# A change to a kernel

A Trainium2 kernel in raw Bass. Each change is traced through the code before it is run; then its result is given, and at the end why.

## The inputs

From the reference program:

~~~python
D_MODEL = 1024
BATCH = 1
SEQ = 256
DEPTH = 1
GRID_W = 64
CTX_LEN = 256
N_MIXERS = 2
A_HEADS = 4
A_DK = 128
A_DV = 256
N_DIR = 2
CHUNK = 64
D_FF = 2816
EPS = 1e-6
A_PROJ = 2 * A_HEADS * A_DK + A_HEADS * A_DV + D_MODEL + 2 * N_DIR * A_HEADS
N_A = sum(1 for i in range(DEPTH) if i % N_MIXERS == 0)
N_B = DEPTH - N_A
DEPTH_2 = 2
N_A_LAYERS = DEPTH_2 // 2
N_B_LAYERS = DEPTH_2 - N_A_LAYERS
N_SUBLAYERS = 3
GLA_HEADS = 4
GLA_DK = D_MODEL // 2 // GLA_HEADS
GLA_DV = D_MODEL // GLA_HEADS
GLA_GATE_RANK = 16
GLA_TAU = 16.0
GLA_CHUNK = 64
MLA_HEADS = 8
QK_NOPE = 128
QK_ROPE = 64
V_HEAD = 128
KV_LORA = 256
Q_LORA = 384
ROPE_THETA = 10000.0
Q_BLOCK = 128
MAX_POS_OFFSET = 1024
_drawn_inputs = setup_inputs
def setup_inputs(seed=0):
    out = dict(first_inputs(seed))
    for name, value in second_inputs(seed + 1).items():
        if name != "x":
            out[name + "_2"] = value
    return out
def setup_inputs(seed=0):
    import zlib
    import numpy as np
    out = dict(_drawn_inputs(seed))
    spreads = {}
    factors = {'g_ffn': 3.145,
     'a_head_gain': 5.197,
     'f_b_conv': 8.0,
     'kv_cond_b_2': 8.0,
     'mla_g_q_2': 3.983}
    for name, (base, spread) in spreads.items():
        noise = np.random.default_rng([zlib.crc32(name.encode()), seed]).standard_normal(out[name].shape)
        drawn = base * np.exp(spread * noise) if base else spread * noise
        out[name] = __import__('jax').numpy.asarray(drawn.astype(out[name].dtype))
    for name, factor in factors.items():
        out[name] = (out[name] * factor).astype(out[name].dtype)
    return out
~~~

## The kernel

This version passes the check below. Parts that the changes do not touch are left out, as marked.

~~~python
import concourse.bass as bass
from concourse import mybir
from contextlib import ExitStack
import numpy as np
D, SEQ, FF = 1024, 256, 2816
P = 128
DT = D // P
FT = FF // P
HEADS, DK, DV, CHUNK = 4, 128, 256, 64
MLA_HEADS, ROPE, Q_LORA = 8, 64, 384
EPS = 1e-6
TILES = 16
CW = TILES * P
# ... lines 14 to 19 left out
N_CHUNKS = C_FFN[-1] + FFN_CHUNKS
EARLY = [C_FFN[1], C_GLA, C_FFN[2], C_FFN[3], C_FFN[4]]
NORMAL = [c for c in range(N_CHUNKS) if c not in EARLY and c - 1 not in EARLY]
STREAM = list(range(N_CHUNKS))
# ... lines 24 to 28 left out
FIRST_MODS = 16
N_UNITS = N_MOD - FIRST_MODS
COND_UNITS = M_COND[0] - FIRST_MODS
RAW_SLOTS, HI_SLOTS = 5, 4
# ... lines 33 to 56 left out
def build(nc, w_stream, m_stream, w_gup, xT, ctxT, c_cols, c_row, c2_row, cols_d, const_d,
          pos_d, out_d):
    f32, f32r, i32 = mybir.dt.float32, mybir.dt.float32r, mybir.dt.int32
    ALU, ACT, AX = mybir.AluOpType, mybir.ActivationFunctionType, mybir.AxisListType
    LN_EXP = "natural_log_exp_and_others"
    ctx = ExitStack()
    with ctx:
# ... lines 64 to 66 left out
        def sem(name):
            if name not in sems:
                sems[name] = ctx.enter_context(nc.semaphore(name))
            return sems[name]
        raw = sb("raw", [P, RAW_SLOTS, CW])
# ... lines 72 to 75 left out
        X = sb("X", [P, 2, D])
        hh = sb("hh", [P, DT, 2, SEQ], f32r)
        hhi, hlo = hh[:, :, 0], hh[:, :, 1]
# ... lines 79 to 108 left out
        mrow = at("mrow", 4, [4, FIRST_MODS * P])
        hid_hi = at("hid_hi", 8, [P, FT, SEQ], f32r)
        hid_lo = at("hid_lo", 8 + FT, [P, FT, SEQ], f32r)
        XF = at("XF", 36, [P, DT, SEQ])
# ... lines 113 to 155 left out
        SQF = at("SQF", 52, [P, DT, SEQ])
# ... lines 157 to 167 left out
        banks = ctx.enter_context(nc.psum_tensor("bank", [P, 8, 512], f32))
        bank = [banks[:, b] for b in range(8)]
# ... lines 170 to 176 left out
        ident, ones = cst("ident"), cst("ones")
        cb2, crow = cst("sel"), cst("madd")
        s_raw = [sem(f"raw_loaded{j}") for j in range(RAW_SLOTS)]
        s_hi, s_lo, s_pe = sem("chunk_rounded"), sem("chunk_rest"), sem("chunk_used")
# ... lines 181 to 184 left out
        def w_hi(c, a, b):
            if c in EARLY or c - 1 in EARLY:
                return whx[:, int(c not in EARLY), a:b]
            return whi[:, hi_slot(c), a:b]
        def hi_free(c):
            if c in EARLY or c - 1 in EARLY:
                n = EARLY.index(c if c in EARLY else c - 1)
                return ((s_pe, C_FFN[0] + FT + 8), (s_pe, C_FFN[1] + FT + 8), (s_st, 3 * HEADS),
                        (s_pe, C_FFN[2] + FT + 8), (s_pv, MLA_HEADS))[n]
            n = NORMAL.index(c) - HI_SLOTS
            return (s_pe, NORMAL[n] + 1) if n >= 0 else None
        def w_lo(c, a, b):
            return wlo[:, c % RAW_SLOTS, a:b]
        units, units_ahead = [0], {}
        THIRD = COND_UNITS + 2
        def unit_slot(u):
            return u % 2 if u < THIRD else (2, 0, 1)[(u - THIRD) % 3]
        def unit_ahead(u):
            return next((v for v in range(u - 1, -1, -1) if unit_slot(v) == unit_slot(u)),
                        COND_UNITS - 1 if u == THIRD else None)
        def unit_loads(u):
# ... lines 206 to 211 stand in the diff
            act.wait_ge(s_raw[c % RAW_SLOTS], 16 * (c // RAW_SLOTS + 1))
            if hi_free(c):
                act.wait_ge(*hi_free(c))
            nc.scalar.activation(w_hi(c, 0, CW), raw[:, c % RAW_SLOTS], ACT.Copy).then_inc(s_hi, 1)
        def dve_split(dve, c):
            if c >= N_CHUNKS:
                return
            units_ahead[c] = units[0]
            dve.wait_ge(s_hi, c + 1)
            nc.vector.tensor_tensor(w_lo(c, 0, CW), raw[:, c % RAW_SLOTS], w_hi(c, 0, CW).bitcast(f32),
                                    ALU.subtract).then_inc(s_lo, 1)
        def mm(out, lhsT, rhs, start):
            return nc.tensor.matmul(out, lhsT, rhs, start=start, stop=True, skip_group_check=True)
        def mm3(out, c, s, rhi, rlo, start):
            wh, wl = w_hi(c, s * P, (s + 1) * P), w_lo(c, s * P, (s + 1) * P)
            mm(out, wh, rhi, start)
            mm(out, wh, rlo, False)
            return mm(out, wl, rhi, False)
        def mm3w(out, c, w, hi, lo, start):
            wh, wl = w_hi(c, w, w + 512), w_lo(c, w, w + 512)
            mm(out, hi, wh, start)
            mm(out, hi, wl, False)
            return mm(out, lo, wh, False)
        def mm3p(out, c, k, hi, lo, start):
            out = out.rearrange("p (c m n) -> p c m n", c=2, m=2)
            wh, wl = [w.rearrange("p c (m k n) -> p c m k n", m=2, k=DT)[:, :, :, k]
                      for w in (whx if c in EARLY else whi[:, hi_slot(c):hi_slot(c) + 2], wlo[:, c % RAW_SLOTS:c % RAW_SLOTS + 2])]
            mm(out, hi, wh, start)
            mm(out, hi, wl, False)
            return mm(out, lo, wh, False)
        def mm2(out, c, s, both, start):
            mm(out, w_hi(c, s * P, (s + 1) * P), both.rearrange("p a n -> p (a n)"), start)
            return mm(out[:, 0:SEQ], w_lo(c, s * P, (s + 1) * P), both[:, 0], False)
        s_h = sem("input_tile_split")
        s_hhi = sem("input_tile_rounded")
        def pe_pair(pe, c, bk, hi=hhi, lo=hlo, last=True, wait=None, between=None):
            pe.wait_ge(s_lo, c + 1)
            for m in range(2):
                if m and between:
                    between()
                for k in range(DT):
                    if m == 0 and wait is not None:
                        pe.wait_ge(s_h, wait + k + 1)
# ... lines 255 to 269 stand in the diff
                for g in range(4):
                    k = k0 + g
                    ins = mm3w(o, c, g * 512, his[n](k), los[n](k), k == 0)
            ins.then_inc(s_pe, 1)
        s_yb = sem("out_group_ready")
        GROUPS = [(t, h) for t in range(2) for h in range(2)]
        def out_bank(t, h):
            return bank[2 * t + h][:]
# ... lines 278 to 282 left out
        def pe_out_chunk(pe, c, k0, hi, lo, first, fourth=None):
            for g in range(2):
                for t, h in GROUPS:
                    if fourth is not None and (t, h, g) == (1, 1, 0):
                        pe.wait_ge(*fourth)
                    ins = mm3w(out_bank(t, h), c, g * D + h * 512, tok(hi, k0 + g, t), tok(lo, k0 + g, t),
# ... lines 289 to 293 left out
        def pe_out_last(pe, c0, k0, hi, lo, order=TAIL, first=lambda: None, second=lambda: None, mid=None):
            for i, n in order:
                t, h = GROUPS[i]
# ... lines 297 to 300 left out
                for g in range(2):
# ... lines 302 to 304 left out
                    ins = mm3w(out_bank(t, h), c0 + n, g * D + h * 512, tok(hi, k, t), tok(lo, k, t), False)
# ... lines 306 to 309 left out
        def pe_out_long(pe, c0, k0, hi, lo, ready=lambda n: None, pre=lambda half: None):
            for i, n in LONG_TAIL:
                t, h = GROUPS[i]
                if (i, n) == (0, n):
                    pe.wait_ge(s_lo, c0 + n + 1)
# ... lines 315 to 317 left out
                for g in range(2):
                    k = k0 + 2 * n + g
                    ins = mm3w(out_bank(t, h), c0 + n, g * D + h * 512, tok(hi, k, t), tok(lo, k, t), False)
# ... lines 321 to 325 left out
        s_sq, s_stat, s_rstd, s_ln = sem("squares"), sem("mean_square"), sem("rstd"), sem("log_mean_square")
        NORMS = [8, 8] + [2] * 4 + [2] + [3]
        N_X1, N_CTX, N_GHEAD, N_KVL, N_QL = 0, 1, 2, 6, 7
        def sq(n):
            return SQF if n < N_KVL else SQL
        def act_squares(act, n, src, wait=None, table=True):
            if table:
                act.preload_act_table_set(LN_EXP)
            for j in range(NORMS[n]):
                if wait is not None:
                    act.wait_ge(*wait(j))
# ... lines 337 to 342 stand in the diff
                pe.wait_ge(s_ln, n)
            for j in range(NORMS[n]):
                pe.wait_ge(s_sq, before + j + 1)
                ins = mm(bank[7][:, (n % 2) * SEQ:(n % 2 + 1) * SEQ], ones, sq(n)[:, j], j == 0)
            ins.then_inc(s_stat, 1)
        def act_rstd(act, n, dim):
            act.wait_ge(s_stat, n + 1)
            if n:
                act.wait_ge(s_rstd, n)
            nc.scalar.activation(lnt[:], bank[7][:, (n % 2) * SEQ:(n % 2 + 1) * SEQ], ACT.Ln, bias=eps[:, 0:1],
                                 scale=1.0 / dim).then_inc(s_ln, 1)
            act.wait_ge(s_ln, n + 1)
# ... lines 355 to 359 left out
        def link(dve, ins):
            vsteps[0] += 1
            ins.then_inc(s_vstep, 1)
            dve.wait_ge(s_vstep, vsteps[0])
# ... lines 364 to 371 left out
        for _name in ("x1", "ctx", "f0", "f1", "gla", "f2", "f3", "kv", "mla", "f4"):
            MODULATED[_name] = _n
            _n += 8 if _name in ("x1", "ctx") else 4 if _name == "kv" else 11
        def dve_modulate(dve, n, A, sh, stage, src, hi=hhi, lo=hlo):
            u0 = U[stage]
            dve.wait_ge(s_rstd, n + 1)
            for j in range(DT + 1):
                if j < DT:
                    if u0 or j >= 3:
                        dve.wait_ge(s_h, u0 + max(j - 2, 0))
                    nc.vector.scalar_tensor_tensor(out=T[:, j % 3], in0=src[:, j], scalar=A(j), in1=rs(n),
                                                   op0=ALU.mult, op1=ALU.mult).then_inc(s_t, 1)
                if j:
                    k = j - 1
                    dve.wait_ge(s_hhi, u0 + k + 1)
# ... lines 387 to 397 stand in the diff
            _n += 4 if _name == "kv" else 8 if _name in ("x1", "ctx", "lstm_y", "gla_y", "mla_y") else 12
        PIECES = ((0, 2), (2, 4), (4, 6), (6, 8))
        def first_ready(name, k):
            return U[name] + k // 2 + 1
        def second_ready(name, k):
            return U[name] + len(PIECES) + k + 1
# ... lines 404 to 425 left out
        def xrow(t, h):
            return X[:, t, h * 512:(h + 1) * 512]
# ... lines 428 to 434 left out
        def pe_pre(pe, pre, t, halves=(0, 1)):
            for half in halves:
                pe.wait_ge(s_xn, 4 * PRES.index(pre) + 2 * t + half + 1)
                for j in range(4 * half, 4 * half + 4):
# ... lines 439 to 442 left out
                    nc.tensor.transpose(turned(t, j), XN[:, j * P:(j + 1) * P], ident).then_inc(s_tpn, 1)
        def pe_turn_out(pe, t):
            for j in range(DT):
                if j % 4 == 0:
                    pe.wait_ge(s_xu, XU["f4"] + 2 * t + j // 4 + 1)
                nc.tensor.transpose(bank[(6, 4)[t] + j // 4][:, (j % 4) * P:(j % 4 + 1) * P],
                                    X[:, t, j * P:(j + 1) * P], ident).then_inc(s_tpn, 1)
# ... lines 450 to 452 left out
        def dve_half(dve, n):
            dve.wait_ge(s_xsq, OTHERS.index(n) + 1)
            nc.vector.tensor_scalar(uu[:, n:n + 1], ss[:, n, 0:1], 1.0 / D, EPS, ALU.mult, ALU.add).then_inc(s_uu, 1)
# ... lines 456 to 458 left out
        def act_row_rstd(act, n, src, wait, out=False, between=None):
# ... lines 460 to 479 left out
        def act_boundary(act, stage):
            pre = NEXT[stage]
            for t in range(2):
# ... lines 483 to 500 left out
                else:
                    act.wait_ge(s_tpn, turned_from(None) + 8 * t + 8)
                    nc.scalar.activation(OUT[:, 4:8, t * P:(t + 1) * P], four(bank[(7, 5)[t]][:]),
                                         ACT.Copy).then_inc(s_fo, 1)
# ... lines 505 to 511 left out
        def act_scaled(act, name, t, tiles):
            m0, _, q = PRE[name]
            p0 = turned_from("f3" if name == "kv" else name)
            act.wait_ge(s_h, U[name] + (2 if name == "kv" else len(PIECES)) * t)
# ... lines 516 to 521 left out
        def dve_scaled(dve, name, tiles):
            m0, _, q = PRE[name]
            dve.wait_ge(s_tpn, turned_from(name) + bank_turned(0, tiles[-1]))
# ... lines 525 to 528 left out
        def dve_first_piece(dve, name, i):
# ... lines 530 to 535 left out
            nc.vector.tensor_copy(part(hhi), TX[:, a:b]).then_inc(s_hhi, 1)
            dve.wait_ge(s_hhi, U[name] + i + 1)
            nc.vector.tensor_tensor(part(hlo), TX[:, a:b], part(hhi).bitcast(f32), ALU.subtract).then_inc(s_h, 1)
# ... lines 539 to 547 left out
        def dve_kv_piece(dve, t, b):
            t0, u0 = MODULATED["kv"] + 2 * t, U["kv"] + 2 * t
# ... lines 550 to 552 left out
            dve.wait_ge(s_hhi, u0 + b + 1)
            nc.vector.tensor_tensor(part(klo), TX[:, 4 * b:4 * b + 4], part(khi).bitcast(f32),
                                    ALU.subtract).then_inc(s_h, 1)
        def dve_second_tiles(dve, name):
            t0, u0 = MODULATED[name] + 3, U[name] + len(PIECES)
            for j in range(DT + 1):
                if j < DT:
                    dve.wait_ge(s_t, t0 + j + 1)
                    nc.vector.tensor_copy(tok(hhi, j, 1), TX[:, j]).then_inc(s_hhi, 1)
                if j:
                    k = j - 1
                    dve.wait_ge(s_hhi, u0 + k + 1)
                    nc.vector.tensor_tensor(tok(hlo, k, 1), TX[:, k], tok(hhi, k, 1).bitcast(f32),
                                            ALU.subtract).then_inc(s_h, 1)
# ... lines 567 to 580 left out
        def dve_update(dve, stage, t, behind=lambda h: None):
            x0 = XU[stage] + (4 if stage == "f0" else 2) * t
            for h in range(2):
                dve.wait_ge(s_tw, twc[0] - 1 + h)
                if stage in PLAIN:
                    nc.vector.tensor_tensor(xrow(t, h), xrow(t, h), TW[:, h], ALU.add).then_inc(s_xu, 1)
                else:
                    n = rn("post", stage, t)
                    dve.wait_ge(s_rr, n + 1)
                    nc.vector.scalar_tensor_tensor(out=xrow(t, h), in0=TW[:, h], scalar=rr[:, n:n + 1],
                                                   in1=xrow(t, h), op0=ALU.mult, op1=ALU.add).then_inc(s_xu, 1)
# ... lines 592 to 636 left out
        def act_gate_row(act, stage, banks):
# ... lines 638 to 641 left out
            for h in range(2):
                nc.scalar.activation(crow[:, h * 512:(h + 1) * 512], bank[banks[h]][:], ACT.Copy).then_inc(s_crow, 1)
# ... lines 644 to 655 left out
        def dve_mod_bias(dve, a, b):
            dve.wait_ge(s_mused, b - FIRST_MODS)
# ... lines 658 to 662 left out
        def dve_gate_coef(dve, stage):
            if stage in PLAIN:
                a = 16 if stage == "lstm" else 40
                dve.wait_ge(s_mused, a + 8 - FIRST_MODS)
                nc.vector.tensor_tensor(mod[:, a:a + 8], mod[:, a:a + 8], cols[:, a:a + 8], ALU.add).then_inc(s_cgo, 1)
# ... lines 668 to 685 left out
        def mcol(a):
            return lambda j: mod[:, a + j:a + j + 1]
# ... lines 688 to 697 left out
        def pe_ffn(pe, f):
            c0, name = C_FFN[f], f"f{f}"
            pe.wait_ge(s_lo, c0 + 2)
            for t in range(2):
                for k in range(DT):
                    pe.wait_ge(s_h, second_ready(name, k) if t else first_ready(name, k))
# ... lines 704 to 720 left out
            for t in range(2, FT):
                pe.wait_ge(s_lo, c0 + t + 1)
# ... lines 723 to 739 left out
            if f == 3:
                pe.wait_ge(s_h, U["kv"] + 4)
            last = FT // 2 - (2 if f > 2 else 3)
            for d in range(last):
                pe.wait_ge(s_lo, c0 + FT + d + 1)
# ... lines 745 to 752 left out
            if f > 2:
                pe.wait_ge(s_lo, c0 + FT + last + 2)
# ... lines 755 to 768 left out
        def act_ffn(act, f, rows=lambda t: None, after=()):
# ... lines 770 to 772 left out
            nc.scalar.activation(TW[:, 0], bank[4][:], ACT.Copy).then_inc(s_ub, 1)
# ... lines 774 to 778 left out
            nc.scalar.activation(TW[:, 1], bank[5][:], ACT.Copy).then_inc(s_ub, 1)
# ... lines 780 to 787 left out
            for t in range(FT):
# ... lines 789 to 791 left out
                else:
# ... lines 793 to 796 left out
                    nc.scalar.activation(GU[:, t % 2], banks[:, b:b + 2, SEQ:], ACT.Copy).then_inc(s_part, 1)
# ... lines 798 to 811 left out
                nc.scalar.activation(hid_hi[:, t], T[:, t % 3], ACT.Copy).then_inc(s_hidhi, 1)
# ... lines 813 to 832 left out
        def dve_ffn(dve, f, after_up=lambda t: None, after=()):
            c0, after = C_FFN[f], dict(after)
            def rest(t):
                dve.wait_ge(s_hidhi, FT * f + t + 1)
                nc.vector.tensor_tensor(hid_lo[:, t], T[:, t % 3], hid_hi[:, t].bitcast(f32),
                                        ALU.subtract).then_inc(s_hid, 1)
            for t in range(FT):
# ... lines 840 to 846 left out
                else:
                    b, (gate, value) = up_pair(t), (GU[:, t % 2, m] for m in range(2))
                    dve.wait_ge(s_part, ADDS * f + t - 1)
                    nc.vector.tensor_tensor(GU[:, t % 2], GU[:, t % 2], banks[:, b:b + 2, 0:SEQ], ALU.add)\
                        .then_inc(s_add, 1)
                    mods(dve, min(UP_UNITS[f][t], 1))
                if f == 0:
# ... lines 854 to 857 left out
                    nc.vector.scalar_tensor_tensor(out=CG[:, 64:256], in0=gate[:, 0:192], scalar=w[0], in1=CG[:, 64:256],
                                                   op0=ALU.mult, op1=ALU.add).then_inc(s_cstep, 1)
                    dve.wait_ge(s_cstep, 2 * t + 2)
                    nc.vector.scalar_tensor_tensor(out=CG[:, 0:192], in0=gate[:, 64:256], scalar=w[2], in1=CG[:, 0:192],
                                                   op0=ALU.mult, op1=ALU.add).then_inc(s_conv, 1)
                if t:
                    rest(t - 1)
                dve.wait_ge(s_silu, FT * f + t + 1)
                if t == 0:
                    dve.wait_ge(s_h, U["kv"] + 4 if f == 3 else U[f"f{f}"] + 12)
# ... lines 868 to 876 left out
            rest(FT - 1)
            for d in range(FT // 2):
                dve_split(dve, c0 + FT + d + 2)
                mods(dve, DOWN_UNITS[f][d])
                if d in after:
                    after[d]()
        s_in = [sem(f"inputs_loaded{j}") for j in range(8)]
        s_gup, s_c2 = sem("gla_gate_weights_loaded"), sem("second_c_loaded")
# ... lines 885 to 890 stand in the diff
        s_eps = sem("eps_set")
        s_qk, s_vb = sem("qk_bank_read"), sem("v_bank_read")
        s_gr = sem("gates_read")
        s_ga, s_gd = sem("gate_exp_ln"), sem("gate_rows")
        s_uT, s_uc = sem("u_columns"), sem("u_columns_read")
        s_os, s_sg = sem("o_bank_read"), sem("o_sigmoid")
        s_s = sem("qk_scores")
        s_arg, s_e = sem("decay_exponents"), sem("decay_weights")
        s_p, s_num, s_rc = sem("weighted_scores"), sem("head_rows"), sem("denominators_inverted")
        s_y0, s_y1, s_yr = sem("first_direction_scaled"), sem("directions_added"), sem("head_rows_rstd")
        s_yn, s_yt = sem("head_rows_normalised"), sem("head_rows_turned")
        s_y = sem("gated_tile")
        EXPS = 6
        def row_bank(t, d):
# ... lines 905 to 934 stand in the diff
                if a >= 3:
                    pe.wait_ge(s_qk, a - 2)
                pe_pair(pe, c + 3 + j, 4 + a % 3, *(((hhi, hlo), (chi, clo))[n]), n == 1)
            keys(0, 0)
            pe.wait_ge(s_lo, c + 3)
            pe.wait_ge(s_ln, 2)
            for n, hi, lo in ((1, hhi, hlo), (0, chi, clo)):
                for k in range(DT):
                    if n == 0:
                        pe.wait_ge(s_h, U["ctx"] + k + 1)
                    ins = mm3(bank[7][:, n * SEQ:(n + 1) * SEQ], c + 2, k, hi[:, k], lo[:, k], k == 0)
# ... lines 946 to 949 left out
            tiles = [(chi, clo, 0), (chi, clo, 1), (hhi, hlo, 0), (hhi, hlo, 1)]
            his = [lambda k, b=b, t=t: b[:, k, t * P:(t + 1) * P] for b, _, t in tiles]
            los = [lambda k, b=b, t=t: b[:, k, t * P:(t + 1) * P] for _, b, t in tiles]
            def values(j):
                pe_wide(pe, c + 5 + j, 4 * (j % 2), [bank[b + 4 * (j // 2)][:] for b in range(4)], his, los)
            pe.wait_ge(s_xc, 4)
# ... lines 956 to 959 left out
            def rows(h):
                if h:
                    pe.wait_ge(s_e, EXPS * h - 1)
                for d in range(2):
                    q = (d * 4 + h) * P
                    ins = mm(bank[2][:, d * SEQ:(d + 1) * SEQ], cst("sel")[0:36, q:q + P], mt[:], True)
                ins.then_inc(s_bc, 1)
            def scores(h):
                if h:
                    pe.wait_ge(s_p, 2 * h)
                for st in range(4):
                    ins = mm(bank[st // 2][:, (st % 2) * SEQ:(st % 2 + 1) * SEQ], K[:, h, st * P:(st + 1) * P],
# ... lines 972 to 996 left out
            def out_chunk(j):
                pe.wait_ge(s_lo, c + 14 + j)
                pe.wait_ge(s_h, U["lstm_y"] + 2 * j + 2)
                if j < 2:
                    pe_out_chunk(pe, c + 13 + j, 2 * j, hhi, hlo, j == 0, None if j else (s_y, 2 * HEADS - 2))
            pe.wait_ge(s_in[5], 16)
# ... lines 1003 to 1005 left out
            for st in range(4):
                ins = nc.tensor.transpose(bank[1][:, st * 36:(st + 1) * 36], ut[:, st * P:(st + 1) * P],
                                          ident[0:36, 0:36])
            for t in range(2):
                ins = nc.tensor.transpose(bank[1][:, (4 + t) * 36:(5 + t) * 36], th[:, t * P:(t + 1) * P],
                                          ident[0:36, 0:36])
# ... lines 1012 to 1040 left out
            out_chunk(1)
            pe.wait_ge(s_y1, 2 * HEADS)
            pe_gate_row(pe, "lstm", (5, 6))
            pe_out_last(pe, c + 15, 4, hhi, hlo, HEAD_TAIL, lambda: out_chunk(2), lambda: out_chunk(3))
        def act_lstm(act):
            c = C_LSTM
            act.wait_ge(s_in[0], 16)
# ... lines 1048 to 1078 stand in the diff
            def values_read(half):
                act.wait_ge(s_pe, c + 7 + 2 * half)
                for b in (1, 3):
                    nc.scalar.activation(V[:, b, 2 * half:2 * half + 2, 0:DV],
                                         bank[b + 4 * half][:].rearrange("p (h v) -> p h v", h=2), ACT.Copy)\
                        .then_inc(s_vb, 1)
            for j in range(9):
# ... lines 1086 to 1106 left out
            def gate_read(j):
                act.wait_ge(s_pe, c + 9 + j + 1)
                nc.scalar.activation(flat(OS[:, 2 * j:2 * j + 2]), bank[3][:], ACT.Copy).then_inc(s_os, 1)
# ... lines 1110 to 1116 left out
            def rows_rstd(h, t):
                u = 2 * h + t
                act.wait_ge(s_y1, u + 1)
                alink(act, nc.scalar.activation(junk[:, t * DV:(t + 1) * DV], YA[:, t], ACT.Square,
# ... lines 1121 to 1124 left out
            def round_head(h):
                for j in (2 * h, 2 * h + 1):
                    act.wait_ge(s_y, j + 1)
                    nc.scalar.activation(hhi[:, j], T[:, j % 4], ACT.Copy).then_inc(s_hhi, 1)
# ... lines 1129 to 1157 left out
            act.preload_act_table_set(LN_EXP)
# ... lines 1159 to 1175 left out
        def dve_lstm(dve):
            c = C_LSTM
            nc.vector.memset(eps[:], EPS)
            nc.vector.memset(c4[:].bitcast(f32), 0.0).then_inc(s_eps, 1)
            nc.vector.memset(gi[:], 0.0)
            nc.vector.memset(ut[:], 0.0)
            nc.vector.memset(mt[:], 0.0)
            nc.vector.memset(th[:], 0.0)
# ... lines 1184 to 1199 stand in the diff
            nc.vector.tensor_tensor(modc[:], pm[:, 1], cols[:, 0:FIRST_MODS], ALU.add)
# ... lines 1201 to 1206 stand in the diff
            for j in range(2):
                dve.wait_ge(s_pe, c + j + 1)
# ... lines 1209 to 1217 stand in the diff
            link(dve, nc.vector.tensor_scalar(g_all[:], bank[7][:], col("b_gate"), None, ALU.add))
            nc.vector.tensor_copy(gi[0:4], g_all[0:4])
            nc.vector.tensor_copy(two(gi[32:36]), two(g_all[32:36])[:, :, ::-1])
            nc.vector.tensor_copy(gf[0:4], g_all[64:68])
            nc.vector.tensor_copy(two(gf[32:36]), two(g_all[96:100])[:, :, ::-1]).then_inc(s_gr, 1)
            mods(dve, 2)
# ... lines 1224 to 1233 left out
            link(dve, nc.vector.scalar_tensor_tensor(out=gf[:], in0=gf[:], scalar=0.0, in1=ga[:], op0=ALU.min,
                                                     op1=ALU.subtract))
            link(dve, nc.vector.tensor_tensor_scan(g_all[0:36], ones[0:36, 0:1].to_broadcast([36, 512]), gf[:], 0.0,
                                                   ALU.mult, ALU.add))
            link(dve, nc.vector.tensor_tensor(gi[:], gi[:], g_all[0:36], ALU.subtract))
            link(dve, nc.vector.tensor_tensor_scan(gf[:], gi[:], gi[:], 0.0, ALU.max, ALU.max))
            nc.vector.tensor_tensor(ga[:], gf[:], g_all[0:36], ALU.add).then_inc(s_gr, 1)
# ... lines 1241 to 1252 left out
            def values_read(half):
                if half == 0:
                    nc.vector.memset(V[:, :, :, DV:], 1.0)
                dve.wait_ge(s_pe, c + 7 + 2 * half)
                for b in (0, 2):
                    nc.vector.tensor_copy(V[:, b, 2 * half:2 * half + 2, 0:DV],
                                          bank[b + 4 * half][:].rearrange("p (h v) -> p h v", h=2)).then_inc(s_vb, 1)
# ... lines 1260 to 1295 left out
            def directions(h, t):
                u = 2 * h + t
                dve.wait_ge(s_y0, u + 1)
                nc.vector.scalar_tensor_tensor(out=YA[:, t], in0=row_bank(t, 1)[:, 0:DV], scalar=den[:, u, 1:2],
                                               in1=YA[:, t], op0=ALU.mult, op1=ALU.add).then_inc(s_y1, 1)
# ... lines 1301 to 1306 left out
            def gated(h):
                dve.wait_ge(s_yt, h + 1)
                dve.wait_ge(s_sg, 1)
                if h >= 2:
                    dve.wait_ge(s_h, U["lstm_y"] + 2 * h - 2)
# ... lines 1312 to 1315 left out
            def rest_head(h):
                for v in range(2):
                    j = 2 * h + v
                    dve.wait_ge(s_hhi, U["lstm_y"] + j + 1)
                    nc.vector.tensor_tensor(hlo[:, j], T[:, j % 4], hhi[:, j].bitcast(f32), ALU.subtract)\
                        .then_inc(s_h, 1)
            dve.wait_ge(s_in[5], 16)
# ... lines 1323 to 1425 left out
        def pe_gla(pe):
            c = C_GLA
            pe.wait_ge(s_lo, c + 2)
            for t in range(2):
                for k in range(DT):
                    pe.wait_ge(s_h, second_ready("gla", k) if t else first_ready("gla", k))
# ... lines 1432 to 1438 left out
            pe.wait_ge(s_lo, c + 3)
# ... lines 1440 to 1474 left out
            def updates(h):
# ... lines 1476 to 1478 left out
                for n in range(3):
                    half = slice(64 * (n % 2), 64 * (n % 2) + 64)
# ... lines 1481 to 1500 left out
            def out_chunk(j):
                pe.wait_ge(s_lo, c + 14 + j)
                pe.wait_ge(s_h, U["gla_y"] + 2 * j + 2)
# ... lines 1504 to 1530 left out
            pe_out_long(pe, c + 14, 2, hhi, hlo, lambda n: pe.wait_ge(s_h, U["gla_y"] + 2 * n + 4),
                        lambda half: pe_pre(pe, "f2", 0, (half,)))
        flat = lambda x: x.rearrange("p a b -> p (a b)")
        def act_gla(act):
# ... lines 1535 to 1539 left out
            nc.scalar.activation(GV[:, 0, 0:512], bank[4][:], ACT.Copy).then_inc(s_gvb, 1)
            act_split(act, c + 3)
            act.wait_ge(s_pe, c + 2)
            nc.scalar.activation(GV[:, 1, 0:512], bank[5][:], ACT.Copy).then_inc(s_gvb, 1)
# ... lines 1544 to 1562 left out
            def keys_read(h):
# ... lines 1564 to 1566 left out
                nc.scalar.activation(flat(kut[h % 2][:]), bank[1][:, 0:SEQ], ACT.Copy).then_inc(s_kut, 1)
# ... lines 1568 to 1573 left out
            def round_head(h):
                for j in (2 * h, 2 * h + 1):
                    act.wait_ge(s_y, 2 * HEADS + j + 1)
                    nc.scalar.activation(hhi[:, j], T[:, j % 2], ACT.Copy).then_inc(s_hhi, 1)
# ... lines 1578 to 1601 left out
        def dve_gla(dve):
# ... lines 1603 to 1652 left out
            def states(h):
# ... lines 1654 to 1657 left out
                for n in range(1, 3):
                    dve.wait_ge(s_st, 3 * h + n)
                    nc.vector.scalar_tensor_tensor(out=ST[h % 2][:, n], in0=ST[h % 2][:, n - 1],
                                                   scalar=eb4[:, 4 * h + n, CHUNK - 1:CHUNK],
                                                   in1=upd(n), op0=ALU.mult, op1=ALU.add).then_inc(s_st, 1)
            def finish_head(h):
                dve.wait_ge(s_rstd, N_GHEAD + h + 1)
                dve.wait_ge(s_r, 4)
                dve.wait_ge(s_h, U["gla_y"] + 2 * h)
# ... lines 1667 to 1673 left out
                for v in range(2):
                    j = 2 * h + v
                    dve.wait_ge(s_hhi, U["gla_y"] + j + 1)
                    nc.vector.tensor_tensor(hlo[:, j], T[:, v], hhi[:, j].bitcast(f32), ALU.subtract)\
                        .then_inc(s_h, 1)
# ... lines 1679 to 1714 left out
        def act_latent(act, l0, n, hi=lhi):
            for j in range(n):
                act.wait_ge(s_lt, l0 + j + 1)
                nc.scalar.activation(hi[:, j], T[:, j], ACT.Copy).then_inc(s_lhi, 1)
        def dve_latent(dve, l0, n, norm, g, srcs, hi=lhi, lo=llo):
# ... lines 1720 to 1723 left out
            for j in range(n):
                dve.wait_ge(s_lhi, l0 + j + 1)
                nc.vector.tensor_tensor(lo[:, j], T[:, j], hi[:, j].bitcast(f32), ALU.subtract).then_inc(s_l, 1)
# ... lines 1727 to 1770 left out
        def pe_kv(pe):
# ... lines 1772 to 1775 left out
            pe.wait_ge(s_h, U["mla"] + 12)
            pe_pair(pe, DQ, 2)
            pe.wait_ge(s_lo, KEYS + 1)
# ... lines 1779 to 1784 left out
            pe.wait_ge(s_lo, DQ_UQ + 1)
# ... lines 1786 to 1798 left out
        def act_kv(act):
# ... lines 1800 to 1805 left out
            for b in (1, 3):
                nc.scalar.activation(flat(KN[:, 2 * b:2 * b + 2]), bank[KEY_BANKS[b]][:], ACT.Copy).then_inc(s_kn, 1)
# ... lines 1808 to 1812 left out
            for t, half, b in VALUE_BANKS[1::2]:
                nc.scalar.activation(VM[:, t, half * 512:(half + 1) * 512], bank[b][:], ACT.Copy).then_inc(s_vm, 1)
        def dve_kv(dve):
# ... lines 1816 to 1836 left out
            for t, half, b in VALUE_BANKS[0::2]:
                nc.vector.tensor_copy(VM[:, t, half * 512:(half + 1) * 512], bank[b][:]).then_inc(s_vm, 1)
        def mla_out(h):
            return halves(QUERY_BANKS[h % 4])[h // 4]
        def pe_mla(pe):
# ... lines 1842 to 1845 left out
            for j, s0, count in ((DQ_UQ, 8, 2), (UQ1, 0, 5), (UQ2, 0, 5)):
                pe.wait_ge(s_lo, j + 1)
# ... lines 1848 to 1877 left out
            def values(h):
                pe.wait_ge(s_ptr, h + 1)
                pe.wait_ge(s_qn, h % 4 + 1)
                if h >= 4:
                    pe.wait_ge(s_h, U["mla_y"] + h - 3)
# ... lines 1883 to 1885 left out
                mm(o[:, P:], v(1), PT[:, h % 2, 2 * P:], False).then_inc(s_pv, 1)
# ... lines 1887 to 1899 left out
            pe.wait_ge(s_lo, c + 1)
            for g in range(2):
                for t, half in GROUPS[2:] + GROUPS[:2]:
                    if g == 0 and (t, half) != (1, 1):
                        pe.wait_ge(s_h, U["mla_y"] + (7 + half if t == 0 else 6))
# ... lines 1905 to 1907 left out
        def act_mla(act):
            c = C_MLA_OUT
            act_split(act, UQ2)
            for b in range(4):
# ... lines 1912 to 1914 left out
                nc.scalar.activation(flat(QN[:, 2 * b:2 * b + 2]), bank[QUERY_BANKS[b]][:], ACT.Copy).then_inc(s_qn, 1)
            def round_head(h):
                act.wait_ge(s_pv, h + 1)
                nc.scalar.activation(hhi[:, h], mla_out(h), ACT.Copy).then_inc(s_hhi, 1)
# ... lines 1919 to 1926 left out
            for h in range(MLA_HEADS):
# ... lines 1928 to 1932 left out
                nc.scalar.activation(PT[:, h % 2], bank[6][:, 0:3 * P], ACT.Copy).then_inc(s_ptr, 1)
# ... lines 1934 to 1942 left out
        def dve_mla(dve):
# ... lines 1944 to 1949 left out
            def softmax(h):
# ... lines 1951 to 1954 left out
                nc.vector.scalar_tensor_tensor(out=s, in0=bank[(5, 4)[h % 2]][:, 0:3 * P], scalar=(P + ROPE) ** -0.5,
                                               in1=cst("amask"), op0=ALU.mult, op1=ALU.add).then_inc(s_scr, 1)
# ... lines 1957 to 1962 left out
            def rest_head(h):
                dve.wait_ge(s_hhi, U["mla_y"] + h + 1)
                nc.vector.tensor_tensor(hlo[:, h], mla_out(h), hhi[:, h].bitcast(f32), ALU.subtract).then_inc(s_h, 1)
# ... lines 1966 to 2031 left out
        def _(sp):
            sp.dma_start(ccol[:], c_cols).then_inc(s_in[0], 16)
            unit = [0]
            def rows(n):
                for u in range(unit[0], min(n, N_UNITS)):
                    if unit_ahead(u) is not None:
                        sp.wait_ge(s_mused, unit_ahead(u) + 1)
                    sp.dma_start(unit_row(u), m_stream[u]).then_inc(s_mod[unit_slot(u)], 16)
                    unit[0] = u + 1
            def chunks(a, b):
# ... lines 2042 to 2048 stand in the diff
                    rows(ahead + (3 if ahead >= COND_UNITS else 2))
# ... lines 2050 to 2058 stand in the diff
            chunks(12, N_CHUNKS)
            rows(N_UNITS)
            for t in range(2):
                for b in range(2):
                    sp.wait_ge(s_fo, 2 * t + 2)
                    sp.dma_start(out_d[:, 4 * b:4 * b + 4, t * P:(t + 1) * P],
                                 OUT[:, 4 * b:4 * b + 4, t * P:(t + 1) * P]).then_inc(s_out, 16)
            sp.wait_ge(s_out, 64)
        @block.gpsimd
        def _(pool):
            pool.wait_ge(s_lo, C_LSTM + 1)
            pool.dma_start(cb[:], c_row.partition_broadcast(P)).then_inc(s_in[4], 16)
# ... lines 2071 to 2078 left out
def _by_output(w):
    return _tiles(w).reshape(P, -1, CW).transpose(1, 0, 2)
def _by_input(w):
    return _tiles(w).transpose(0, 2, 1, 3).reshape(P, -1, CW).transpose(1, 0, 2)
def _wide(w):
    k, m = w.shape
    return w.reshape(k // P, P, m // 512, 512).transpose(1, 2, 0, 3).reshape(P, -1, CW).transpose(1, 0, 2)
def _up_pairs(w):
    k = w.shape[0]
    t = _tiles(w).reshape(P, 2, FT, k // P, P)
    return t.transpose(0, 2, 1, 3, 4).reshape(P, FT, CW).transpose(1, 0, 2)
# ... lines 2090 to 2120 left out
def kernel(**inputs):
# ... lines 2122 to 2157 left out
    w_stream = np.ascontiguousarray(np.concatenate(stream, axis=0))
# ... lines 2159 to 2187 left out
~~~

## The check

Each version is built for the chip and then run in the instruction-level simulator with its race detector on. The run must end, and the outputs must be finite and agree with the reference within bounds. A version can fail by a data race, a semaphore race, a deadlock, NaN or inf, wrong values, a read of memory that it has not written, or a refusal by the build. The simulator fills memory that was never written with NaN and refuses most reads of bytes that still belong to an earlier tile.

## Change 1, to the kernel above

~~~diff
--- before.py
+++ after.py
@@ -206,6 +206,27 @@
             return sum(unit_slot(v) == unit_slot(u) for v in range(u + 1))
         def unit_row(u):
             return cb[:] if unit_slot(u) == 2 else mring[:, unit_slot(u)]
+        HALF = CW // 2
+        s_rawh = {c: sem(f"raw_half_loaded{c}") for c in (0, DT - 1)}
+        s_hih, s_loh = sem("chunk_half_rounded"), sem("chunk_half_rest")
+        def act_first_half(act, c):
+            if c in s_rawh:
+                act.wait_ge(s_rawh[c], 16)
+            else:
+                act.wait_ge(s_raw[c % RAW_SLOTS], 16 * (c // RAW_SLOTS + 1))
+            if hi_free(c):
+                act.wait_ge(*hi_free(c))
+            nc.scalar.activation(w_hi(c, 0, HALF), raw[:, c % RAW_SLOTS, 0:HALF], ACT.Copy).then_inc(s_hih, 1)
+        def act_second_half(act, c):
+            act.wait_ge(s_raw[c % RAW_SLOTS], 16 * (c // RAW_SLOTS + 1))
+            nc.scalar.activation(w_hi(c, HALF, CW), raw[:, c % RAW_SLOTS, HALF:], ACT.Copy).then_inc(s_hi, 1)
+        def dve_halves(dve, c):
+            units_ahead[c] = units[0]
+            for half, (rounded, rest) in enumerate(((s_hih, s_loh), (s_hi, s_lo))):
+                a = half * HALF
+                dve.wait_ge(rounded, c + 1)
+                nc.vector.tensor_tensor(w_lo(c, a, a + HALF), raw[:, c % RAW_SLOTS, a:a + HALF],
+                                        w_hi(c, a, a + HALF).bitcast(f32), ALU.subtract).then_inc(rest, 1)
         def act_split(act, c):
             if c >= N_CHUNKS:
                 return
@@ -255,15 +276,28 @@
                     ins = mm3(bank[bk][:, m * SEQ:(m + 1) * SEQ], c, m * DT + k, hi[:, k], lo[:, k], k == 0)
             if last:
                 ins.then_inc(s_pe, 1)
-        def pe_first_chunks(pe, u0, parts):
-            for k in range(DT):
-                pe.wait_ge(s_h, u0 + k + 1)
-                for c, b, tiles in parts:
-                    for m in range(tiles):
-                        ins = mm3(b[:, m * SEQ:(m + 1) * SEQ], c, m * DT + k, hhi[:, k], hlo[:, k],
-                                  k == 0 and m == 0)
-                    if k == DT - 1:
-                        ins.then_inc(s_pe, 1)
+        def pe_first_chunks(pe, u0, c):
+            def high(k, n):
+                for m in range(2):
+                    w = w_hi(c + n, (m * DT + k) * P, (m * DT + k + 1) * P)
+                    mm(bank[4 + n][:, m * SEQ:(m + 1) * SEQ], w, hhi[:, k], k == 0 and m == 0)
+                    mm(bank[4 + n][:, m * SEQ:(m + 1) * SEQ], w, hlo[:, k], False)
+            pe.wait_ge(s_hi, c + 1)
+            for k in range(DT + 2):
+                if k < DT:
+                    pe.wait_ge(s_h, u0 + k + 1)
+                    high(k, 0)
+                if k == 2:
+                    pe.wait_ge(s_hi, c + 2)
+                if k >= 2:
+                    high(k - 2, 1)
+            for n in range(2):
+                pe.wait_ge(s_lo, c + n + 1)
+                for k in range(DT):
+                    for m in range(2):
+                        ins = mm(bank[4 + n][:, m * SEQ:(m + 1) * SEQ],
+                                 w_lo(c + n, (m * DT + k) * P, (m * DT + k + 1) * P), hhi[:, k], False)
+                ins.then_inc(s_pe, 1)
         def pe_wide(pe, c, k0, outs, his, los):
             pe.wait_ge(s_lo, c + 1)
             for n, o in enumerate(outs):
@@ -337,6 +371,22 @@
                 if n and j == 0:
                     act.wait_ge(s_stat, n)
                 nc.scalar.activation(sq(n)[:, j], src(j), ACT.Square).then_inc(s_sq, 1)
+        s_pair = sem("squares_paired")
+        def act_first_squares(act):
+            act.wait_ge(s_in[3], 16)
+            for j in range(0, DT, 4):
+                nc.scalar.activation(SQF[:, j:j + 4], XF[:, j:j + 4], ACT.Square).then_inc(s_sq, 4)
+        def dve_first_pairs(dve):
+            for j in (0, 4):
+                dve.wait_ge(s_sq, j + 4)
+                ins = nc.vector.tensor_tensor(SQF[:, j:j + 2], SQF[:, j:j + 2], SQF[:, j + 2:j + 4], ALU.add)
+            link(dve, ins)
+            nc.vector.tensor_tensor(SQF[:, 0:2], SQF[:, 0:2], SQF[:, 4:6], ALU.add).then_inc(s_pair, 1)
+        def pe_first_stat(pe):
+            pe.wait_ge(s_pair, 1)
+            for j in range(2):
+                ins = mm(bank[7][:, 0:SEQ], ones, SQF[:, j], j == 0)
+            ins.then_inc(s_stat, 1)
         def pe_stat(pe, n):
             before = sum(NORMS[:n])
             if n:
@@ -387,11 +437,12 @@
                     nc.vector.scalar_tensor_tensor(out=lo[:, k], in0=T[:, k % 3], scalar=sh(k),
                                                    in1=hi[:, k].bitcast(f32), op0=ALU.add,
                                                    op1=ALU.subtract).then_inc(s_h, 1)
-        def act_modulate(act, sh, stage, hi=hhi):
+        def act_modulate(act, sh, stage, hi=hhi, between=lambda j: None):
             t0 = MODULATED[stage]
             for j in range(DT):
                 act.wait_ge(s_t, t0 + j + 1)
                 nc.scalar.activation(hi[:, j], T[:, j % 3], ACT.Identity, bias=sh(j)).then_inc(s_hhi, 1)
+                between(j)
         U, _n = {}, 0
         for _name in ("x1", "ctx", "lstm_y", "f0", "f1", "gla", "gla_y", "f2", "f3", "kv", "mla", "mla_y", "f4"):
             U[_name] = _n
@@ -885,6 +936,7 @@
         s_out = sem("output_stored")
         s_bc = sem("decay_rows_broadcast")
         s_scol, s_c4h, s_c4 = sem("c_silu"), sem("c_rounded"), sem("c_split")
+        s_mg, s_mrow2 = sem("first_mods_group"), sem("last_mods_rows")
         s_mrow, s_mT, s_mm0 = sem("first_mods_rows"), sem("first_mods_columns"), sem("first_mods_read")
         s_xt, s_xc = sem("x_tokens_transposed"), sem("x_tokens_copied")
         s_cb = sem("c_rows_silu")
@@ -905,30 +957,42 @@
             return bank[4 + 2 * t + d]
         def turned_bank(h):
             return bank[3 if h < HEADS - 1 else 4]
+        X_BANKS = (4, 5, 6, 0)
         def pe_lstm(pe):
             c = C_LSTM
+            def turn_x(n):
+                t, h = GROUPS[n]
+                for j in range(4):
+                    ins = nc.tensor.transpose(bank[X_BANKS[n]][:, j * P:(j + 1) * P],
+                                              XF[:, 4 * h + j, t * P:(t + 1) * P], ident)
+                ins.then_inc(s_xt, 1)
             pe.wait_ge(s_c4, 1)
             for k in range(DT):
                 if k == 4:
                     pe.wait_ge(s_in[6], 16)
-                    pe_stat(pe, N_X1)
-                pe.wait_ge(s_lo, k + 1)
+                    pe.wait_ge(s_in[3], 16)
+                    for n in range(3):
+                        turn_x(n)
+                    pe_first_stat(pe)
                 for g in range(4):
+                    if g % 2 == 0:
+                        pe.wait_ge((s_loh, s_lo)[g // 2], k + 1)
                     mm(bank[g][:], c4[:, k], w_hi(k, g * 512, (g + 1) * 512), k == 0)
                     ins = mm(bank[g][:], c4[:, k], w_lo(k, g * 512, (g + 1) * 512), False)
+                    if k == DT - 1 and g < 3:
+                        ins.then_inc(s_mg, 1)
                 ins.then_inc(s_pe, 1)
-            pe.wait_ge(s_mrow, 4)
-            for m in range(FIRST_MODS):
-                ins = nc.tensor.transpose(bank[4][:, 4 * m:4 * m + 4], mrow[:, m * P:(m + 1) * P], ident[0:4, 0:4])
+            pe.wait_ge(s_ln, 1)
+            for g in range(4):
+                pe.wait_ge((s_mrow, s_mrow2)[g // 2], g % 2 + 1)
+                for m in range(4 * g, 4 * g + 4):
+                    ins = nc.tensor.transpose(bank[7][:, SEQ + 4 * m:SEQ + 4 * m + 4], mrow[:, m * P:(m + 1) * P],
+                                              ident[0:4, 0:4])
             ins.then_inc(s_mT, 1)
-            for t in range(2):
-                for j in range(DT):
-                    ins = nc.tensor.transpose(out_bank(t, j // 4)[:, (j % 4) * P:(j % 4 + 1) * P],
-                                              XF[:, j, t * P:(t + 1) * P], ident)
-            ins.then_inc(s_xt, 1)
+            turn_x(3)
+            pe.wait_ge(s_xc, 3)
+            pe_first_chunks(pe, U["x1"], c)
             pe.wait_ge(s_mm0, 1)
-            pe.wait_ge(s_lo, c + 2)
-            pe_first_chunks(pe, U["x1"], [(c, bank[4], 2), (c + 1, bank[5], 2)])
             pe_stat(pe, N_CTX)
             def keys(j, n):
                 a = 2 + 2 * j + n
@@ -1048,31 +1112,37 @@
             nc.scalar.activation(scol[:], ccol[:], ACT.Silu).then_inc(s_scol, 1)
             act.wait_ge(s_scol, 1)
             act.wait_ge(s_eps, 1)
+            act.preload_act_table_set(LN_EXP)
             for n in range(2):
                 nc.scalar.activation(c4[:, :, 2 * n:2 * n + 1], scol[:, :, n:n + 1], ACT.Copy).then_inc(s_c4h, 1)
+            def halves_of(j):
+                act_first_half(act, j)
+                act_second_half(act, j)
+            def x_tokens(n):
+                act.wait_ge(s_xt, n + 1)
+                t, h = GROUPS[n]
+                nc.scalar.activation(xrow(t, h), bank[X_BANKS[n]][:], ACT.Copy).then_inc(s_xc, 1)
             for j in range(4):
-                act_split(act, j)
-            act_squares(act, N_X1, lambda j: XF[:, j], lambda j: (s_in[3], 16), False)
-            act_split(act, 4)
-            act_split(act, 5)
-            act_split(act, 6)
-            act_split(act, 7)
-            act_split(act, c)
-            act_split(act, c + 1)
-            act.wait_ge(s_pe, 8)
-            for g in range(2):
-                nc.scalar.activation(mrow[:, g * 512:(g + 1) * 512], bank[g][0:4], ACT.Copy).then_inc(s_mrow, 1)
-            act.preload_act_table_set(LN_EXP)
+                halves_of(j)
+            act_first_squares(act)
+            x_tokens(0)
+            halves_of(4)
+            x_tokens(1)
+            for j in range(5, 8):
+                halves_of(j)
             act_rstd(act, N_X1, D)
-            act_modulate(act, mcol(0), "x1")
+            act_first_half(act, c)
+            for g in (2, 3):
+                act.wait_ge(*((s_mg, 3) if g == 2 else (s_pe, DT)))
+                nc.scalar.activation(mrow[:, g * 512:(g + 1) * 512], bank[g][0:4], ACT.Copy).then_inc(s_mrow2, 1)
+            act_second_half(act, c)
+            act_modulate(act, mcol(0), "x1", between=lambda j: act_split(act, c + 1) if j == 0 else None)
             act_split(act, c + 2)
             act_squares(act, N_CTX, lambda j: XC[:, j], lambda j: (s_in[2], 16), False)
             act_split(act, c + 3)
             act_rstd(act, N_CTX, D)
             act_modulate(act, lambda j: modc[:, j:j + 1], "ctx", chi)
-            act.wait_ge(s_xt, 1)
-            for t in range(2):
-                nc.scalar.activation(xrow(t, 1), out_bank(t, 1), ACT.Copy).then_inc(s_xc, 1)
+            x_tokens(3)
             act.wait_ge(s_in[4], 16)
             nc.scalar.activation(cb[:], cb[:], ACT.Silu).then_inc(s_cb, 1)
             act.preload_act_table_set(LN_EXP)
@@ -1184,16 +1254,19 @@
             dve.wait_ge(s_c4h, 2)
             nc.vector.tensor_tensor(c4[:, :, 1:4:2], scol[:], c4[:, :, 0:4:2].bitcast(f32), ALU.subtract)\
                 .then_inc(s_c4, 1)
-            for j in range(c + 1):
-                dve_split(dve, j)
-            dve.wait_ge(s_pe, 8)
-            for g in range(2, 4):
+            for j in range(DT):
+                dve_halves(dve, j)
+                if j == 3:
+                    dve_first_pairs(dve)
+                    dve.wait_ge(s_xt, 3)
+                    nc.vector.tensor_copy(xrow(1, 0), bank[X_BANKS[2]][:]).then_inc(s_xc, 1)
+            for g in range(2):
+                dve.wait_ge(s_mg, g + 1)
                 nc.vector.tensor_copy(mrow[:, g * 512:(g + 1) * 512], bank[g][0:4]).then_inc(s_mrow, 1)
-            dve_split(dve, c + 1)
             dve.wait_ge(s_in[1], 16)
             dve.wait_ge(s_mT, 1)
             nc.vector.tensor_reduce(CG[:, 0:2 * FIRST_MODS],
-                                    bank[4][:, 0:4 * FIRST_MODS].rearrange("p (m t) -> p m t", t=2), AX.X, ALU.add)\
+                                    bank[7][:, SEQ:SEQ + 4 * FIRST_MODS].rearrange("p (m t) -> p m t", t=2), AX.X, ALU.add)\
                 .then_inc(s_mm0, 1)
             dve.wait_ge(s_mm0, 1)
             pm = CG[:, 0:2 * FIRST_MODS].rearrange("p (m t) -> p t m", t=2)
@@ -1201,6 +1274,8 @@
             link(dve, nc.vector.tensor_tensor(mod[:, 0:FIRST_MODS], pm[:, 0], cols[:, 0:FIRST_MODS], ALU.add))
             dve_coef_pre(dve, 1, 8, col("g_mix", 0, 8))
             dve_modulate(dve, N_X1, cq(1), mcol(0), "x1", XF)
+            dve_split(dve, c)
+            dve_split(dve, c + 1)
             dve_coef_pre(dve, 0, 8, col("g_mix", 0, 8), modc)
             dve_split(dve, c + 2)
             dve_split(dve, c + 3)
@@ -1209,9 +1284,6 @@
                 nc.vector.tensor_copy(flat(Q[:, 2 * j:2 * j + 2]), bank[4 + j][:]).then_inc(s_qk, 1)
             dve_modulate(dve, N_CTX, cq(0), lambda j: modc[:, j:j + 1], "ctx", XC, chi, clo)
             nc.vector.memset(gf[:], 0.0)
-            dve.wait_ge(s_xt, 1)
-            for t in range(2):
-                nc.vector.tensor_copy(xrow(t, 0), out_bank(t, 0)).then_inc(s_xc, 1)
             two = lambda x: x.rearrange("p (a b) -> p a b", a=2)
             dve_split(dve, c + 4)
             dve.wait_ge(s_pe, c + 3)
@@ -2042,7 +2114,12 @@
                 for c in range(a, b):
                     if c >= RAW_SLOTS:
                         sp.wait_ge(s_pe, c - RAW_SLOTS + 1)
-                    sp.dma_start(raw[:, c % RAW_SLOTS], w_stream[STREAM[c]]).then_inc(s_raw[c % RAW_SLOTS], 16)
+                    a = 0
+                    if c in s_rawh:
+                        a = HALF
+                        sp.dma_start(raw[:, c % RAW_SLOTS, 0:a], w_stream[STREAM[c], :, 0:a]).then_inc(s_rawh[c], 16)
+                    sp.dma_start(raw[:, c % RAW_SLOTS, a:], w_stream[STREAM[c], :, a:])\
+                        .then_inc(s_raw[c % RAW_SLOTS], 16)
                     if c in EARLY and c != C_GLA and c != C_FFN[2]:
                         continue
                     ahead = units_ahead[c - 2] if c > DT + 3 else -2
@@ -2050,9 +2127,9 @@
             chunks(0, 4)
             sp.dma_start(XF[:], xT).then_inc(s_in[3], 16)
             sp.dma_start(con[:, 0:2 * P], const_d[:, 0:2 * P]).then_inc(s_in[6], 16)
-            chunks(4, 6)
+            chunks(4, 8)
             sp.dma_start(cols[:], cols_d).then_inc(s_in[1], 16)
-            chunks(6, 10)
+            chunks(8, 10)
             sp.dma_start(XC[:], ctxT).then_inc(s_in[2], 16)
             chunks(10, 12)
             sp.dma_start(con[:, 2 * P:], const_d[:, 2 * P:]).then_inc(s_in[5], 16)
~~~

### Trace

1. The hunks in order.
- Hunk 1 adds `act_first_half`, `act_second_half`, `dve_halves`, and semaphores `s_rawh[0]`, `s_rawh[7]`, `s_hih`, `s_loh`; buffers `raw`, `whi`, `wlo`.
- Hunk 2 rewrites `pe_first_chunks`: banks 4 and 5, waits on `s_hi`, `s_h`, `s_lo`, two `s_pe` increments.
- Hunk 3 adds paired squares: `SQF`, `s_sq` by 4, `s_pair`, bank 7 columns 0:256.
- Hunk 4 adds `between` to `act_modulate`.
- Hunk 5 adds `s_mg` and `s_mrow2`.
- Hunk 6 (PE) adds `turn_x` on banks 4, 5, 6, 0, and puts the mods transposes in bank 7 from column 256.
- Hunk 7 (ACT) reorders splits, mrow copies (g=2,3) and the x copies.
- Hunks 8 to 10 (DVE): halves, pairs, mrow g=0,1, later splits of chunks 8 and 9, one X copy.
- Hunks 11 and 12 (SP): chunks 0 and 7 load in halves, and `cols` loads after chunk 7.

2. Raw loads. Can a half be read before its bytes land? Chunk 0: `s_rawh[0]` reaches 16 for columns 0:1024, `s_raw[0]` reaches 16 for the rest; `act_second_half` waits 16*(0+1). Chunk 7 is slot 2: `s_raw[2]` gets 16 from chunk 2 and 16 from the second half of chunk 7, and the wait is 16*(1+1)=32. The first half has its own semaphore, so the two DMAs in flight do not share a count, which is the hazard that the Trainium skill's page on DMA warns of. `a = 0` inside the loop rebinds `a`, but `range(a, b)` is already evaluated. The chunk 5 load into slot 0 waits `s_pe` >= 1, after both halves were used. Closed.

3. Counts of halves. `s_hih` goes up once per `act_first_half`, for 0..7 then 8; `dve_halves(c)` waits c+1, and chunk 8 leaves it at 9 unread. `s_hi` goes up from `act_second_half` 0..7, then 8, then `act_split(9)`: 9, 10. `dve_split(8)` waits 9 and reads the whole chunk; ACT is a strict FIFO and the second half follows the first. For `wlo`, chunk 5 overwrites slot 0 after `s_hih` >= 6, behind ACT's `hi_free(5)` = `s_pe` >= 2. Closed.

4. Mods loop on PE. g=0 waits `s_loh` >= k+1, g=2 waits `s_lo` >= k+1, and g=1,3 lie in the same halves. At k=7, g=0,1,2 raise `s_mg` to 1,2,3 and g=3 raises `s_pe` to 8. DVE reads bank 0 at `s_mg` 1 and bank 1 at 2; ACT reads bank 2 at 3 and bank 3 at `s_pe` >= `DT`. Each bank's last matmul is the one that carries the increment. Closed.

5. Paired squares. Is `.then_inc(s_sq, 4)` consistent? Two instructions give 4 and 8; DVE waits `j + 4` = 4, 8. `pe_stat(N_CTX)` uses `before = 8` and waits from 9, so the total is unchanged. The Trainium skill's overview states compute semaphores step by 1, so an increment of 4 is a question for the build; it also describes DMA completion increments larger than 1, but does not say that an engine instruction refuses one. This stays as residual risk.

6. Pair adds. The first add writes `SQF[:, 0:2]` without a semaphore, the second writes 4:6 and is linked; the third reads both. The VectorE queue is a strict FIFO, and the skill says the next DVE op does not start until the pipe empties, except where ops are not held. The second add's completion comes behind the first's on that queue, and one intervening DVE op also removes the stale read in the skill's measurement. The sum is (0+2)+(4+6) and (1+3)+(5+7), so PE's two matmuls cover all eight tiles. `s_pair` >= 1 precedes them. ACT's next write of `SQF` waits `s_stat` >= 1, which follows PE's read. Closed.

7. First deadlock check, k=4. PE needs `s_lo` >= 4 for k<4, then `s_in[6]`, `s_in[3]`, three `turn_x`, then `s_pair`. SP issues XF and `con` right after chunks 0..3, with no wait. ACT does halves 0..3, the squares, then `x_tokens(0)` on `s_xt` >= 1. DVE does halves 0..3, pairs on `s_sq` 8, then `s_xt` >= 3. PE emits `turn_x` before it waits for `s_pair`, and DVE performs the pairs before it waits for `s_xt`; no cycle. ACT's `halves_of(4)` needs chunk 4 (no SP wait) and `s_pe` >= 1, already met. Closed.

8. Bank ownership of the turned x. Banks 4 and 5 are read by ACT, bank 6 by DVE, each counted in `s_xc`. PE waits `s_xc` >= 3 before `pe_first_chunks`. Could the fourth increment stand in for one of three? `x_tokens(3)` comes after `act_rstd(N_CTX)`, which waits `s_stat` >= 2, raised by PE only after that wait. So the three are fixed. `GROUPS` is (0,0),(0,1),(1,0),(1,1), so DVE's `xrow(1, 0)` matches `X_BANKS[2]` = 6, and index 3 is `xrow(1, 1)`. Bank 0 for `turn_x(3)` was read by DVE before `s_mrow` 1, on which PE waited. The visible next writer of bank 0 is `values`, behind `s_xc` >= 4; lines 946 to 949 are left out. Keys with a=2 write bank 6, also behind the wait for 3.

9. Bank 7. ACT's Ln reads columns 0:256 and raises `s_ln`; PE waits `s_ln` >= 1 before it transposes into 256:320. The waits run g=0: `s_mrow` 1, g=1: 2, g=2: `s_mrow2` 1, g=3: 2; m=4g..4g+3 reads exactly columns g*512 on. DVE reduces after `s_mT`, raises `s_mm0`, and PE waits `s_mm0` before `pe_stat(N_CTX)` writes 256:512. During the reduce PE is in banks 0, 4, 5 only. No collision.

10. `pe_first_chunks` accumulation. For n=0, k=0, m=0 `start` clears the bits of bank 4; m=1 begins with start False on clear bits, which overwrites, as the PSUM page of the skill describes. Bank 5 starts at loop k=2 with high(0,1); loop k=8, 9 give high(6,1), high(7,1), which needs no new `s_h`. The three products hi*hi, hi*lo and lo*hi all appear once. `s_pe` becomes 9 then 10, as the Q copies expect.

11. Second deadlock check. ACT order: rstd x1, first half of 8 (load waits `s_pe` >= 4, slot free at `s_pe` >= 5), mrow g=2 at `s_mg` 3 and g=3 at `s_pe` 8, second half, modulate j=0, split 9 (`s_pe` >= 6), modulate j=1..7. DVE's modulate waits `s_hhi` for each tile, delayed by split 9 but not by PE. PE at k=2 waits `s_hi` >= 10, which ACT gives with no need of `s_pe` >= 9. DVE then splits 8 and 9, satisfying `s_lo` 9 and 10. Splits 10 and 11 need `s_pe` >= 7 and 8 only. `cols` follows chunk 7, whose load waits `s_pe` >= 3, well before DVE's `s_in[1]` wait. No cycle.

12. Tables and scalars. LN_EXP is preloaded after Silu and before any Ln; Copy and Square follow it as filler functions, and `cb` Silu is followed by its own preload. `mod` is written before `s_t` is raised, so ACT's bias read is ordered. The x1 `T` slots still wait `s_h` at j>=3. `XF` is last read by `turn_x(3)` and the modulate, both ahead of the `s_pe` values that later writers use, as far as printed; the overlay lines are left out. The change adds seven new semaphores.

13. Weighing. No fault follows from the printed lines. The riskiest new access is the early reuse of banks 4 and 5 by `pe_first_chunks`, closed by `pe.wait_ge(s_xc, 3)`. Residual risks are the increment of 4, the unlinked first pair add and the hidden overlays. The forecast is a pass.

Verdict before the run: it passes the check (chance of passing: 83 in 100).

### Result

The version passed the check. It also gave the right result on a Trainium2 chip.

## Why change 1 passed

A near version failed with a data race:

~~~text
PsumBankConflict: PSUM bank conflict (core 0): PE WRITE(bank) and the earlier Activation READ(bank) both use PSUM bank 7, partitions 0-31, and nothing orders them: the earlier instruction is Activation instruction #24 and engine PE is only synchronized with Activation instructions through #23.
Prior Instruction I-8164 : ACT Activation wait:S[mean_square]>=1 out=[dt.float32@lnt_set:[[256, 128], [1, 256]]] in=[dt.float32@bank_set+3584:[[4096, 128], [1, 256]], dt.float32@eps_set:[[1, 128], [1, 1]], 0.0009765625, 0] func=ActivationFunctionType.Ln  update:S[log_mean_square]++1
[cut]
~~~

From that version to this one:

~~~diff
--- before.py
+++ after.py
@@ -983,4 +983,5 @@
                         ins.then_inc(s_mg, 1)
                 ins.then_inc(s_pe, 1)
+            pe.wait_ge(s_ln, 1)
             for g in range(4):
                 pe.wait_ge((s_mrow, s_mrow2)[g // 2], g % 2 + 1)
~~~

`pe_first_stat` puts the sum of squares in bank 7, columns 0:256, and ACT's `Ln` in `act_rstd` reads it there. The change also moves the first-mods transposes from bank 4 to bank 7, columns 256:320.

The columns are disjoint but the bank is the same. The Trainium skill's PSUM page says that two engines may not access one bank and quadrant at once, whatever the address. The message applies that rule to partitions 0-31.

The first transposes (g = 0 and 1) wait only for `s_mrow`. DVE raises it after `s_mg`, which PE raises itself, and after `dve_halves`, which waits for ACT only through the second half of chunk 7, the ACT instruction just before the `Ln`. So the `Ln` is not behind it. `s_mrow2` does come from ACT after the `Ln`, but PE waits for it only at g = 2.

`pe.wait_ge(s_ln, 1)` before the loop closes this, because `act_rstd` attaches `.then_inc(s_ln, 1)` to the `Ln` itself. The near version differs by just that line. Its message names `PE WRITE(bank)` against ACT's `Ln` at `bank_set+3584` (7 * 512, so bank 7), with PE synchronised only through Activation #23 while the `Ln` is #24.

On the other side, DVE's reduce of bank 7 is separated from `pe_stat(pe, N_CTX)` by `pe.wait_ge(s_mm0, 1)`.

The trace in hindsight. The forecast was right. Step 9 decided it: it names the `Ln` read of columns 0:256, the transposes into 256:320 and the `s_ln` wait between them.

Step 13 ranks the reuse of banks 4 and 5 as the riskiest access; the one break that a run shows is the bank 7 pair of step 9.

The result settles the doubt of step 5: `.then_inc(s_sq, 4)` builds and passes. It raises no fault on the unlinked first pair add of step 6; the chip run also gave the right result.

Steps 3, 7 and 11 rest on chunk numbers whose definitions are left out, step 8 on the next writer of bank 0, and step 12 on hidden overlays.

To carry over. When a change moves PE writes into a PSUM bank where another engine still reads other columns, check that PE waits for that read to complete before its first write. A wait for a third engine's semaphore helps only if, when it raised it, that engine was synchronised, directly or through others, with the reading engine's instructions through the read.
